# A change to a kernel

A Trainium2 kernel in raw Bass. Each change is traced through the code before it is run; then its result is given, and at the end why.

## The inputs

From the reference program:

~~~python
D_MODEL = 1024
BATCH = 1
SEQ = 512
DEPTH = 1
CHUNK = 64
MAX_STREAM_CHUNKS = 64
POOL_WINDOWS = (2, 4, 8, 16)
POOL_GROUPS = len(POOL_WINDOWS)
D_POOL = D_MODEL // 2
POOL_GW = D_POOL // POOL_GROUPS
D_CONV = D_MODEL // 2
CONV_WIDTH = 31
N_HEADS = 8
QK_NOPE = 64
QK_ROPE = 32
V_HEAD = 64
Q_LORA = 384
KV_LORA = 256
ROPE_THETA = 10000.0
Q_BLOCK = 128
N_BRANCH = 3
OFF_CONV = D_POOL
OFF_Q = OFF_CONV + 2 * D_CONV
OFF_KV = OFF_Q + Q_LORA
OFF_KR = OFF_KV + KV_LORA
OFF_GATE = OFF_KR + QK_ROPE
D_IN = OFF_GATE + N_BRANCH * D_MODEL
IN_SPLITS = (OFF_CONV, OFF_Q, OFF_KV, OFF_KR, OFF_GATE)
N_EXPERTS = 16
N_GROUPS = 4
EXPERTS_PER_GROUP = N_EXPERTS // N_GROUPS
TOPK_GROUPS = 1
TOP_K = 2
D_EXPERT = 512
MOE_BLOCK = 128
D_PLE = 256
DEEPNORM_ALPHA = (2 * DEPTH) ** 0.25
DEEPNORM_BETA = (8 * DEPTH) ** -0.25
LN_EPS = 1e-5
RMS_EPS = 1e-6
DEPTH_2 = 2
N_EVEN = (DEPTH_2 + 1) // 2
N_ODD = DEPTH_2 // 2
ALPHA = (2 * DEPTH_2) ** 0.25
BETA = (8 * DEPTH_2) ** -0.25
def setup_inputs(seed=0):
    out = dict(first_inputs(seed))
    for name, value in second_inputs(seed + 1).items():
        if name != "x":
            out[name + "_2"] = value
    return out
def setup_inputs(seed=0):
    import zlib
    import numpy as np
    out = dict(_drawn_inputs(seed))
    spreads = {}
    factors = {'conv_ln_b': 3.173,
     'q_norm_g': 5.097,
     'kv_norm_g': 4.255,
     'ssm_conv_b_2': 8.0,
     'ssm_d_2': 3.714,
     'ssm_norm_g_2': 8.0,
     'ffn_conv_b_2': 8.0}
    for name, (base, spread) in spreads.items():
        noise = np.random.default_rng([zlib.crc32(name.encode()), seed]).standard_normal(out[name].shape)
        drawn = base * np.exp(spread * noise) if base else spread * noise
        out[name] = jnp.asarray(drawn.astype(out[name].dtype))
    for name, factor in factors.items():
        out[name] = (out[name] * factor).astype(out[name].dtype)
    return out
~~~

## The kernel

This version passes the check below. Parts that the changes do not touch are left out, as marked.

~~~python
from contextlib import ExitStack
import numpy as np
import concourse.bass as bass
from concourse import mybir
F32 = mybir.dt.float32
I32 = mybir.dt.int32
ALU = mybir.AluOpType
ACT = mybir.ActivationFunctionType
AX = mybir.AxisListType
P = 128
S = 512
D = 1024
C8 = D // P
NT = S // P
# ... lines 15 to 32 left out
NEG = -1e30
TWO_PI = 2.0 * np.pi
# ... lines 35 to 39 left out
AUX = [("ln_in_0", 2), ("ln_in_1", 2), ("qrms", 1), ("kvrms", 1), ("uv", 4), ("poolw", 4), ("att", 4 * HEADS1), ("convln", 4), ("proj", 2), ("ln1", 5),
       ("logits", 2), ("xtok1", 9), ("count", 1), ("slots", 1), ("mout0", 4), ("ln2_0", 2), ("mout1", 4), ("ln2_1", 2),
       ("dt", 1), ("acst", 1), ("btok", 2), ("xtok", 8), ("cb", 2),
# ... lines 43 to 52 left out
A0, _ = starts(AUX, 1)
# ... lines 54 to 63 left out
CST = [("mean_d", 128), ("ln_eps", 1), ("rms_eps", 1), ("zero", 1), ("one", 1),
       ("ln_in_g", 8), ("ln_in_b", 8), ("ident", 128), ("ones", 128), ("mean_p", 128), ("mask_fox", 128), ("mask_mla", 128), ("mask_ssd", 128), ("invcnt", 64),
# ... lines 66 to 75 left out
SSM = dict(ZS=0, XBC=4096, Y=10240, SUMS=14336, T=18432, BT=18432, XDT=19456, ONE=23568, CB=25616, DT=26640,
           DTV=29712, DTE=30224, ACS=30736, TK=31248)
# ... lines 78 to 80 left out
class Count:
    def __init__(self, sem):
        self.sem, self.n, self.i, self.per = sem, 0, None, 0
    def inc(self, ins):
        ins.then_inc(self.sem, 1)
# ... lines 86 to 97 left out
def build(nc, w_stream, x, p, positions, par, cst, x_tok, y_slots, out):
    with ExitStack() as ctx:
        def sb(name, cols, dt=F32):
            return ctx.enter_context(nc.sbuf_tensor(name, [P, cols], dt))
        def sem(name):
            return ctx.enter_context(nc.semaphore(name))
        ring = sb("ring", NS * SLAB * P)
        Xt, Rt, SQt = sb("X", C8 * S), sb("R", C8 * S), sb("SQ", C8 * S)
        X, R, SQ = (t[:, :].rearrange("p (c s) -> p c s", s=S) for t in (Xt, Rt, SQt))
# ... lines 107 to 112 left out
        slab_full = [sem(f"slab_full{i}") for i in range(NS)]
        slab_used = sem("slab_used")
        e_full, e_used = [sem(f"e_full{i}") for i in range(ES // 2)], sem("e_used")
        e_mfull, e_afull, x_index, pool_waited = (
            sem(n) for n in ("e_mfull", "e_afull", "x_index", "pool_waited"))
        e_mout, e_aout = [sem(f"e_mout{i}") for i in range(4)], [sem(f"e_aout{i}") for i in range(4)]
        m_full, a_full = sem("m_full"), sem("a_full")
        m_out = [sem(f"m_out{i}") for i in range(4)]
        a_out = [sem(f"a_out{i}") for i in range(4)]
        first_loaded, raw_full, raw_scaled = sem("first_loaded"), sem("raw_full"), sem("raw_scaled")
        x_loaded = [sem(f"x_loaded{n}") for n in range(len(X_PARTS))]
        loaded, acs_stored = sem("loaded"), sem("acs_stored")
        acs_row = [sem(f"acs_row{n}") for n in range(4)]
        dve_step, act_step = sem("dve_step"), sem("act_step")
        ln_centred, ln_rstd, ln_scaled = sem("ln_centred"), sem("ln_rstd"), sem("ln_scaled")
        ln_squared, ln_done = sem("ln_squared"), sem("ln_done")
        r_centred, r_squared, r_sums, r_mean2, r_var, r_std, r_scaled, x_done = (
            sem(n) for n in ("r_centred", "r_squared", "r_sums", "r_mean2", "r_var", "r_std", "r_scaled", "x_done"))
        conv_in, pads_zero, pool_mixed, rope_q, k_rope, k_rope_in = (
            sem("conv_in"), sem("pads_zero"), sem("pool_mixed"), sem("rope_q"), sem("k_rope"), sem("k_rope_in"))
        att_q, att_v, att_masked, att_max, att_rs, att_prob = (
            sem(n) for n in ("att_q", "att_v", "att_masked", "att_max", "att_rs", "att_prob"))
        merged = sem("merged")
        b_full = [sem(f"b_full{n}") for n in range(2)]
        b_prod, b_copy, b_sum, b_out, b_weights, b_inputs = (
            sem(n) for n in ("b_prod", "b_copy", "b_sum", "b_out", "b_weights", "b_inputs"))
        routed, xtok_sent, experts_known, slots_split, table_known = (
            sem(n) for n in ("routed", "xtok_sent", "experts_known", "slots_split", "table_known"))
        tok_sum, y_filled, gate_done, r_early, in_gate = (
            sem(n) for n in ("tok_sum", "y_filled", "gate_done", "r_early", "in_gate"))
        half_summed, half_centred, half_squared, half_squares, half_scaled, half_done = (
            sem(n) for n in ("half_summed", "half_centred", "half_squared", "half_squares", "half_scaled", "half_done"))
        xg_loaded, yo_sent = [sem(f"xg_loaded{n}") for n in range(2)], [sem(f"yo_sent{n}") for n in range(2)]
# ... lines 146 to 153 stand in the diff
        f_e, f_ln, f_cum, f_rows, f_ones = (
            sem(n) for n in ("f_e", "f_ln", "f_cum", "f_rows", "f_ones"))
        out_done = sem("out_done")
        def pc(name, j=0, rows=slice(0, P)):
            if name in CST0:
                return cstt[rows, CST0[name] + j:CST0[name] + j + 1]
            return part[rows, PAR0[name] + j:PAR0[name] + j + 1]
        def column(i, per, base):
            return part[:, base:base + 1] if i is None else part[:, bass.ds(i * per + base, 1)]
        def pmat(name, k, w):
            return part[:, PAR0[name] + k * w:PAR0[name] + (k + 1) * w]
        def cm(name, w=P, rows=slice(0, P)):
            return cstt[rows, CST0[name]:CST0[name] + w]
        def ar(at, n, w=S, rows=slice(0, P)):
            return arena[rows, at:at + n * w].rearrange("p (c s) -> p c s", s=w)
        ident, ones, mean_p, mean_d = cm("ident"), cm("ones"), cm("mean_p"), cm("mean_d")
# ... lines 170 to 180 left out
        YG, MT = ar(_o["YG"], 2 * NT, D), ar(_o["MT"], 4, D)
# ... lines 182 to 205 left out
        LANE = ar(_o["SGB"], 2 * NT, P)
# ... lines 207 to 229 left out
        ZS, XBC, BT, CBS = ar(_s["ZS"], 8), ar(_s["XBC"], 12), ar(_s["BT"], 2), ar(_s["CB"], 2)
        XDT, DX, ROW = ar(_s["XDT"], 4, 1024), R[:, 0:6], ar(_s["ONE"], 4)
        YY = ar(_s["Y"], 16)
        DTB = ar(_s["DT"], 6)
        DT, DTE, ACS, TK = (arena[:, _s[n]:_s[n] + S] for n in ("DTV", "DTE", "ACS", "TK"))
# ... lines 235 to 237 left out
        EB, LB, MB, CSB = R[:, 0:2], R[:, 2:4], R[:, 4:6], R[:, 6:8]
# ... lines 239 to 321 left out
        ATT = {
# ... lines 323 to 348 left out
        RNORM = {name: dict(index=n, first=T0[stage] + {"wout": -4, "fout": -4, "sout": 4, "down0": -6, "down1": -6}.get(stage, 0), alpha=alpha)
# ... lines 350 to 360 left out
        HALF = (slice(0, H), slice(H, S))
# ... lines 362 to 397 left out
        SHIFT = Rt[:, 7 * S:7 * S + 4]
# ... lines 399 to 408 left out
        def a_ready(eng, t, i=None, per=0):
            eng.wait_ge(a_full, lin(i, per, t + 1))
        def m_read(eng, t, i=None, per=0):
            eng.wait_ge(m_out[t % 4], lin(i, per // 4, t // 4 + 1))
        def a_read(eng, t, i=None, per=0):
            eng.wait_ge(a_out[t % 4], lin(i, per // 4, t // 4 + 1))
# ... lines 415 to 426 left out
        def abank(t):
            return bank[4 + t % 4]
# ... lines 429 to 540 left out
        def _(pe):
# ... lines 542 to 601 left out
            def stats_of_sum(name, sem, mean, mean2, between=None):
                n, t = NORMS[name], A0[name]
                if n["ln"]:
                    a_read(pe, t - 4)
                    pe.wait_ge(sem, mean)
# ... lines 607 to 611 left out
                pe.wait_ge(sem, mean2)
# ... lines 613 to 1301 left out
            for g in range(2):
                t = A0["cb"] + g
                a_read(pe, t - 4)
                for c in range(NT):
                    cs = slice(c * P, (c + 1) * P)
# ... lines 1307 to 1310 left out
            for c in range(NT - 1):
                for g in range(2):
                    t = A0["state"] + 2 * c + g
                    pe.wait_ge(ssd_dx, 2 * c + g + 1)
# ... lines 1315 to 1320 left out
            for j in range(C8):
# ... lines 1322 to 1326 left out
                pe.wait_ge(ssd_m, 2 * j + 2)
                pe.wait_ge(ssd_e, 2 * j + 2)
                pe.wait_ge(ssd_prev, 4 * j + 4)
                for c in range(NT):
                    cs = slice(c * P, (c + 1) * P)
# ... lines 1332 to 1445 left out
        def _(act):
# ... lines 1447 to 1453 left out
            def normalise(name, between=None):
# ... lines 1455 to 1457 left out
                act.activation(STD[:, :], abank(t)[:, :], ACT.Sqrt, bias=cm(n["eps"], 1),
                               scale=1.0 / (n["c"] * P)).then_inc(a_out[t % 4], 1)
# ... lines 1460 to 1467 left out
            def square(name, m, h=0):
                cs = r_columns(name, m, h)
# ... lines 1470 to 1475 left out
                act.activation(square_of(m)[:, cs], R[:, m, cs], ACT.Square).then_inc(r_squared, 1)
            def deviation(name, h):
                n, t, cs = 2 * RNORM[name]["index"] + h, A0[name] + 1 + 2 * h, HALF[h]
                a_ready(act, t)
                act.activation(RSTD[:, cs], abank(t)[:, 0:H], ACT.Square).then_inc(r_mean2, 1)
                act.wait_ge(r_var, n + 1)
                act.activation(STD[:, cs], STD[:, cs], ACT.Sqrt, bias=cm("ln_eps", 1)).then_inc(r_std, 1)
            def scale_and_shift(name, h):
                for k in range(C8):
                    act.wait_ge(r_scaled, 16 * RNORM[name]["index"] + 8 * h + k + 1)
                    act.activation(X[:, k, HALF[h]], R[:, k, HALF[h]], ACT.Identity, bias=pc(name + "_b", k),
                                   scale=pc(name + "_g", k)).then_inc(x_done, 1)
# ... lines 1488 to 1503 left out
            def half_deviation(name, h):
                t = A0[f"{name}_{h}"] + 1
                a_ready(act, t)
                act.activation(STD[:, HALF[h]], abank(t)[:, 0:H], ACT.Sqrt, bias=cm("ln_eps", 1))\
                    .then_inc(a_out[t % 4], 1)
            def half_scale_and_shift(name, h):
                n = LN[name]
                at = 10 * n["index"] + 4 * n["halves"].index(h)
                for k in range(C8):
                    act.wait_ge(half_scaled, at + k // 2 + 1)
                    act.activation(X[:, k, HALF[h]], n["src"][:, k, HALF[h]], ACT.Identity, bias=pc(name + "_b", k),
                                   scale=pc(name + "_g", k)).then_inc(half_done, 1)
# ... lines 1516 to 1520 left out
            def attention(name, early, later=None, between=None):
                a = ATT[name]
                def exps(h, part, i=None):
                    for n in (2 * part, 2 * part + 1):
# ... lines 1525 to 1529 left out
                        act.activation(a["PR"][:, 4 * (h % 2) + q, 0:(q + 1) * P], mbank(t)[:, 0:(q + 1) * P], ACT.Exp,
                                       bias=stat[:, 16 + c:17 + c],
                                       accum_out=stat[:, c + 4:c + 5]).then_inc(m_out[t % 4], 1)
                def transposed(h, n, i=None):
                    t, at, w = transposed_tile(name, h, n), (0, 512, 896)[n], (512, 384, 384)[n]
                    a_ready(act, t, i, 8)
                    act.activation(a["PTS"][h % 2][:, at:at + w], abank(t)[:, 0:w], ACT.Copy).then_inc(a_out[t % 4], 1)
                def output(h, n, i=None):
# ... lines 1538 to 1540 left out
                    act.activation(o, abank(t)[:, 0:H], ACT.Copy).then_inc(a_out[t % 4], 1)
# ... lines 1542 to 1581 left out
            def in_deviation(h):
                t = IN_SQUARE[h]
                a_ready(act, t)
                act.activation(STD[:, HALF[h]], abank(t)[:, 0:H], ACT.Sqrt, bias=cm("ln_eps", 1))\
                    .then_inc(a_out[t % 4], 1)
# ... lines 1587 to 1590 left out
            for k in range(C8):
                act.wait_ge(x_loaded[max(k // 2 - 1, 0)], 16)
                act.activation(RAW[:, k, 0:H], X[:, k, HALF[0]], ACT.Identity, bias=cm("zero", 1),
                               scale=pc("ln_in_g", k)).then_inc(raw_scaled, 1)
# ... lines 1595 to 1601 left out
            for t in range(4):
                act.wait_ge(raw_full, t + 1)
                act.activation(SHIFT[:, t:t + 1], mbank(t)[:, H:H + 1], ACT.Copy).then_inc(raw_scaled, 1)
# ... lines 1605 to 1609 left out
            def gate(k):
                t = T0["in"] + 2 * k + 1
                act.wait_ge(half_scaled, 8 + k + 1)
                act.activation(MSG[:, k, HALF[0]], mbank(t)[:, HALF[0]], ACT.Sigmoid,
                               bias=SHIFT[:, 2 * k + 1:2 * k + 2])
# ... lines 1615 to 1617 left out
            act.activation(SIN, RT[:, 0], ACT.Sin, bias=cm("zero", 1)).then_inc(act_step, 1)
            act.activation(COS, RT[:, 1], ACT.Sin, bias=cm("zero", 1)).then_inc(act_step, 1)
            step.n = 2
            def first_copy(stage, p, i=None):
# ... lines 1622 to 1625 left out
                act.activation(b, a, ACT.Copy).then_inc(st_copy, 1)
            def copies(stage, p, i=None, behind=None, begun=False):
# ... lines 1628 to 1633 left out
                act.activation(PROD[stage], e, ACT.Copy).then_inc(st_copy, 1)
# ... lines 1635 to 1639 left out
                act.activation(c, b, ACT.Copy).then_inc(st_copy, 1)
# ... lines 1641 to 1660 left out
            act.activation(UP[:, 3, 16:16 + S], mbank(t)[:, :], ACT.Copy).then_inc(m_out[t % 4], 1)
# ... lines 1662 to 1685 left out
            def split_heads(dst, t, j, scale):
                m_ready(act, t)
                act.activation(dst[0:64, 2 * j], mbank(t)[0:64, :], ACT.Copy, scale=scale).then_inc(act_step, 1)
# ... lines 1689 to 1694 left out
            def latent_values():
                for k in range(4):
                    t = A0["uv"] + k
                    a_ready(act, t)
                    act.activation(ATT["att"]["V"][:, k], abank(t)[:, :], ACT.Copy).then_inc(a_out[t % 4], 1)
            def pooled_chunks():
                for g in range(4):
                    t = A0["poolw"] + g
                    a_ready(act, t)
                    act.activation(ZB[:, g], abank(t)[:, :], ACT.Identity, bias=cm("zero", 1),
                                   scale=pc("pool_scale", g)).then_inc(a_out[t % 4], 1)
# ... lines 1706 to 1710 left out
            def gate_outputs(p):
# ... lines 1712 to 1717 left out
                g, bias = 2 * (p % 2), [pc("b_gate", 2 * p + n) for n in range(2)]
                outputs("gates", p, GS[:, g], GS[:, g + 1], fn=ACT.Sigmoid, bias1=bias[0], bias2=bias[1])
                act.wait_ge(st_sum, st_at("sum", "gates", p, 2))
                act.activation(GS[:, g + 1, H:S], GS[:, g + 1, H:S], ACT.Sigmoid, bias=bias[1]).then_inc(gate_done, 1)
            def branch_copy(p, q):
# ... lines 1723 to 1725 left out
                if q == 1:
                    if j:
                        act.wait_ge(b_out, 4 * j - 1)
                    act.activation(b, a, ACT.Copy).then_inc(b_copy, 1)
                elif q == 2:
                    if j:
                        act.wait_ge(b_sum, 2 * j)
                    act.activation(BPROD, e, ACT.Copy).then_inc(b_copy, 1)
                else:
                    if j:
                        act.wait_ge(b_out, 4 * j)
                    act.activation(c, b, ACT.Copy).then_inc(b_copy, 1)
# ... lines 1738 to 1744 left out
            def logits_out(h):
                t = A0["logits"] + h
                a_ready(act, t)
                for r in (0, 32, 64, 96):
                    ins = act.activation(LOGITS[r:r + 16, HALF[h]], abank(t)[r:r + 16, 0:H], ACT.Copy)
                ins.then_inc(a_out[t % 4], 1)
            def first_logits_out():
                act.activation(stat[:, 52:53], cm("one", 1), ACT.Sigmoid, bias=cm("zero", 1))
# ... lines 1753 to 1758 left out
            def x_by_token(first, last):
                for n in range(first, last):
                    t, q, half = xtok_tile(n), n // 2, n % 2
                    a_ready(act, t)
                    act.activation(XTK[:, q, half * S:(half + 1) * S], abank(t)[:, :], ACT.Copy)\
                        .then_inc(a_out[t % 4], 1)
# ... lines 1765 to 1771 left out
            def ple_gate(m, h=0):
                t, cs = pg_tile(m, h), HALF[h] if m >= 6 else slice(0, S)
                m_ready(act, t)
                act.activation(PG[:, m, cs], mbank(t)[:, 0:cs.stop - cs.start], ACT.Sigmoid).then_inc(m_out[t % 4], 1)
# ... lines 1776 to 1783 left out
            def hidden(b, i=None):
                t = actt_tile(b)
                ea_ready(act, t, i)
                act.activation(ACTT, abank(t)[:, :], ACT.Copy).then_inc(e_aout[t % 4], 1)
            def first_half_out(b, i=None):
# ... lines 1789 to 1792 left out
                act.activation(YO[:, b % 2, 0:S], ebank(t)[:, :], ACT.Copy).then_inc(e_mout[t % 4], 1)
# ... lines 1794 to 1817 left out
            def log1p_in(b, src_tile, bias):
                t = A0[src_tile]
                a_ready(act, t)
                act.activation(b[0:16, 0], abank(t)[0:16, :], ACT.Identity, bias=pc(bias, 0, slice(0, 16)))
                act.activation(b[0:16, 2], abank(t)[32:48, :], ACT.Copy)
                act.activation(b[0:16, 3], abank(t)[64:80, :], ACT.Copy)
                act.activation(b[0:16, 5], abank(t)[96:112, :], ACT.Copy).then_inc(a_out[t % 4], 1)
            def log1p_exp(b, n):
                act.wait_ge(dt_ln, 2 * n + 1)
                act.activation(b[0:16, 2], b[0:16, 1], ACT.Exp, scale=-1.0).then_inc(dt_e, 1)
# ... lines 1828 to 1830 left out
            def to_ends():
                act.wait_ge(dte, 1)
                for c in range(NT):
                    last = ACS[0:16, (c + 1) * P - 1:(c + 1) * P]
                    ins = act.activation(DTE[0:16, c * P:(c + 1) * P], ACS[0:16, c * P:(c + 1) * P], ACT.Exp,
                                         bias=last, scale=-1.0)
                ins.then_inc(a_neg, 1)
            def xbc_silu(t):
                act.wait_ge(xbc_conv, 4 + t + 1)
                act.activation(XBC[:, t], XA[:, t % 4], ACT.Silu, bias=pc("ssm_conv_b", t)).then_inc(xbc_done, 1)
# ... lines 1841 to 1843 left out
            act.activation(stat[0:16, 50:51], pc("a_log", 0, slice(0, 16)), ACT.Exp).then_inc(a_neg, 1)
            for n in range(4):
                act.wait_ge(st_prod, ST["s_in"]["prod"] + n + 1)
                act.activation((IN1, IN2)[n % 2][:, n // 2], st_bank("s_in", n)[:, :], ACT.Copy).then_inc(st_out, 1)
# ... lines 1848 to 1860 left out
                copies("s_in", 12 + q)
                if q:
                    xbc_silu(2 * q - 2)
                    xbc_silu(2 * q - 1)
                n = 2 * (q % 2)
                free = (xbc_conv, 4 + 2 * max(q - 1, 0))
                outputs("s_in", 12 + q, XP[:, n, 3:3 + S], XP[:, n + 1, 3:3 + S], free1=free, free2=free)
            for m in range(4):
                copies("s_in", 18 + m)
                if m == 0:
                    xbc_silu(10)
                    xbc_silu(11)
                else:
                    z_silu(m - 1)
                outputs("s_in", 18 + m, ZS[:, 2 * m], ZS[:, 2 * m + 1], fn=ACT.Silu)
# ... lines 1876 to 1902 stand in the diff
            normalise("grms0")
            act.wait_ge(sc_y, 8)
            squares("grms1")
            normalise("grms1")
            residual_norm("lnm0")
            def ffn(layer, after):
                stage = f"up{layer}"
                def silu(p, i):
                    k = 2 * ((p + 1) % 2) + 1
                    act.wait_ge(ffn_conv, lin(i, 4, 48 * layer + 4 + 2 * p))
                    act.activation(TF[:, k], TF[:, k], ACT.Silu).then_inc(ffn_silu, 1)
                def pair(p, i):
                    copies(stage, p, i)
                    silu(p, i)
# ... lines 1917 to 1920 left out
                for n in range(2):
                    act.wait_ge(st_prod, ST[stage]["prod"] + n + 2)
                    act.activation(FP[:, n, 2:2 + S], st_bank(stage, 2 + n)[:, :], ACT.Copy).then_inc(st_out, 1)
# ... lines 1924 to 1939 left out
            def heads_of(j, cs, v):
                for h in range(2):
                    ins = act.activation(QK[0:64, 2 * j + h, cs], v[64 * h:64 * h + 64, :], ACT.Copy,
                                         scale=ATT["fatt"]["scale"] if j < C8 else 1.0)
                ins.then_inc(st_out, 1)
            for j in range(2):
                act.wait_ge(st_prod, ST["fqk"]["prod"] + j + 2)
                heads_of(j, slice(0, S), st_bank("fqk", 2 + j))
            for p in range(1, C8):
# ... lines 1949 to 1958 left out
                if p < 4:
                    act.wait_ge(st_sum, st_at("sum", "fqk", p, 2))
                    v = QK[0:64, 4 * p + 2:4 * p + 4, HALF[1]]
                    act.activation(v, v, ACT.Copy, scale=ATT["fatt"]["scale"])
# ... lines 1963 to 1966 left out
            def value_copies(n, g, t):
                a, e, b, c = (value_bank(t, m) for m in range(4))
                act.wait_ge(st_prod, value_at("prod", n, g, t))
                if n == 1:
                    act.activation(b, a, ACT.Copy).then_inc(st_copy, 1)
                if n == 2:
                    act.activation(VALUE_PROD[t], e, ACT.Copy).then_inc(st_copy, 1)
                if n == 3:
                    if t == 0:
                        act.wait_ge(st_out, value_at("out", 3, 0, 0) if g else st_at("out", "fqk", C8, 0))
                    act.activation(c, b, ACT.Copy).then_inc(st_copy, 1)
            def value_outputs(n, g, t):
                a, _, b, c = (value_bank(t, m) for m in range(4))
                act.wait_ge(st_prod, value_at("prod", (4, 6, 7)[n - 1], g, t))
                if n == 1:
                    act.activation(value_out(g, t, 0, 0), a, ACT.Copy).then_inc(st_out, 1)
                if n == 2:
                    act.activation(value_out(g, t, 1, 0), b, ACT.Copy).then_inc(st_out, 1)
                if n == 3:
                    act.activation(value_out(g, t, 0, 1), c, ACT.Copy).then_inc(st_out, 1)
# ... lines 1987 to 2007 left out
        def _(dve):
# ... lines 2009 to 2011 left out
            def norm_dve(name, between=None, behind=None):
                n = NORMS[name]
                t = A0[name]
                if n["ln"]:
                    a_ready(dve, t)
# ... lines 2017 to 2022 left out
                    dve.engine_nop().then_inc(a_out[t % 4], 1)
# ... lines 2024 to 2045 left out
            def attention(name, around=None, behind=None):
# ... lines 2047 to 2070 left out
                def transposed(h, i=None):
                    t = transposed_tile(name, h, 1)
                    a_ready(dve, t, i, 8)
                    dve.tensor_copy(a["PTS"][h % 2][:, 512:896], abank(t)[:, 0:384]).then_inc(a_out[t % 4], 1)
# ... lines 2075 to 2151 left out
            def residual_norm(name, last_gate=None):
# ... lines 2153 to 2156 left out
                def shift(m):
# ... lines 2158 to 2164 left out
                    else:
                        ins.then_inc(a_out[t0 % 4], 1)
                def add_tile(m, h):
                    cs = r_columns(name, m, h)
# ... lines 2169 to 2174 left out
                def add_sum(m, h):
                    cs = r_columns(name, m, h)
# ... lines 2177 to 2179 left out
                def add_square(m, h):
                    cs = r_columns(name, m, h)
# ... lines 2182 to 2188 left out
                def variance(h):
                    t, cs = t0 + 2 + 2 * h, HALF[h]
                    a_ready(dve, t)
                    dve.wait_ge(r_mean2, 2 * index + h + 1)
                    dve.tensor_tensor(STD[:, cs], abank(t)[:, 0:H], RSTD[:, cs], ALU.subtract).then_inc(r_var, 1)
                    dve.wait_ge(r_var, 2 * index + h + 1)
                    dve.engine_nop().then_inc(a_out[t % 4], 1)
                def centre_chunk(k, h):
                    t, cs = t0 + 1 + 2 * h, HALF[h]
# ... lines 2198 to 2200 left out
                    else:
                        ins.then_inc(a_out[t % 4], 1)
# ... lines 2203 to 2217 left out
                def eight_by_units(stage):
# ... lines 2219 to 2285 left out
                    dve.tensor_tensor(R[:, 7], R[:, 7], abank(t0)[:, :], ALU.subtract).then_inc(a_out[t0 % 4], 1)
# ... lines 2287 to 2405 left out
            def half_centre(name, h):
# ... lines 2407 to 2412 left out
                dve.engine_nop().then_inc(a_out[t % 4], 1)
# ... lines 2414 to 2444 left out
            def in_centred(h, n):
                dve.wait_ge(half_centred, C8 + n)
                dve.engine_nop().then_inc(a_out[IN_MEAN[h] % 4], 1)
# ... lines 2448 to 2529 left out
            dve.tensor_scalar(RT[:, 0], A, cm("sign", 1), None, ALU.mult).then_inc(rope_q, 1)
# ... lines 2531 to 2628 left out
            def merge(n):
# ... lines 2630 to 2638 left out
                dve.tensor_tensor(RT[:, m % 2], abank(t)[:, :], g, ALU.mult).then_inc(a_out[t % 4], 1)
# ... lines 2640 to 2783 left out
            dve.tensor_reduce(RANK.rearrange("p (q e) -> p q e", e=16), parts[:, :, 0:16, :], AX.X, ALU.add)\
                .then_inc(a_out[t % 4], 1)
# ... lines 2786 to 2886 left out
            dve.scalar_tensor_tensor(out=by_tile(DEST), in0=each_tile(WSTART), scalar=float(P), in1=place_in,
                                     op0=ALU.mult, op1=ALU.add).then_inc(a_out[t % 4], 1)
# ... lines 2889 to 2930 left out
            dve.tensor_tensor(MAP, MAPPED, cm("iota", NB), ALU.add).then_inc(table_known, 1)
# ... lines 2932 to 2950 left out
            dve.engine_nop().then_inc(a_out[t % 4], 1)
# ... lines 2952 to 2988 left out
            def ple(m, h=0):
                cs = slice(0, S) if m < 4 else HALF[h]
# ... lines 2991 to 3010 left out
            def ln2_add(h):
                sync()
                t = A0[f"mout{h}"]
                for j in range(4):
                    a_ready(dve, t + j)
                    dve.tensor_tensor(pairs(R, j, h), pairs(R, j, h),
                                      abank(t + j)[:, :].rearrange("p (k s) -> p k s", s=H), ALU.add)\
                        .then_inc(a_out[(t + j) % 4], 1)
# ... lines 3019 to 3080 left out
            def time_steps():
# ... lines 3082 to 3089 left out
                for c in range(NT):
                    cs = slice(c * P, (c + 1) * P)
                    ins = dve.tensor_tensor_scan(ACS[0:16, cs], ones[0:16, :], ab[:, cs], 0.0, ALU.mult, ALU.add)
                ins.then_inc(dte, 1)
# ... lines 3094 to 3155 left out
                dve.wait_ge(xbc_conv, 4 + 2 * q + 2)
            for m in range(4):
                shared_sums("s_in", 18 + m, ZS[:, 2 * m + 1, H:S], more=m < 3)
            a_read(dve, A0["acst"])
            for c in range(NT):
                for g in range(2):
                    t = A0["xtok"] + 2 * c + g
                    a_ready(dve, t)
                    src = abank(t)[:, :].rearrange("p (h f) -> p h f", f=64)
                    def by_head(n):
                        a = 64 * n + 16 * c + 8 * g
                        return TK[:, a:a + 8].rearrange("p (h o) -> p h o", o=1).to_broadcast([P, 8, 64])
                    if c < NT - 1:
                        dve.tensor_tensor(DX[:, 2 * c + g].rearrange("p (h f) -> p h f", f=64), src, by_head(2),
# ... lines 3170 to 3175 stand in the diff
                a_read(dve, A0["state"] + n)
            def finish_pair(j):
                t = pair_tile(j)
                a_ready(dve, t)
                dve.scalar_tensor_tensor(out=YY[:, 8 + j], in0=XBC[:, j], scalar=pc("ssm_d", j), in1=abank(t)[:, :],
                                         op0=ALU.mult, op1=ALU.add).then_inc(a_out[t % 4], 1)
# ... lines 3182 to 3196 stand in the diff
                    a_ready(dve, pair_tile(j - 1))
# ... lines 3198 to 3204 stand in the diff
                                                 scalar=EB[:, h % 2, (c + 1) * P - 1:(c + 1) * P],
                                                 in1=SQ[:, 2 * c + g, f], op0=ALU.mult, op1=ALU.add)\
                            .then_inc(ssd_prev, 1)
                        dve.wait_ge(ssd_prev, 2 * h + c)
                if j < 4:
                    t = T0["sout"] + j
                    m_ready(dve, t)
                    dve.scalar_tensor_tensor(out=FIRST[:, j], in0=X[:, 4 + j], scalar=ALPHA2, in1=mbank(t)[:, :],
                                             op0=ALU.mult, op1=ALU.add).then_inc(m_out[t % 4], 1)
            norm_dve("grms0")
            finish_pair(C8 - 2)
            finish_pair(C8 - 1)
            norm_dve("grms1", lambda: add_squares("grms1").then_inc(sc_y, 1))
            for n in range(4):
# ... lines 3219 to 3279 left out
            def forgetting():
# ... lines 3281 to 3285 left out
                for c in range(NT):
                    cs = slice(c * P, (c + 1) * P)
                    init = ab[:, c * P - 1:c * P] if c else 0.0
                    step.inc(dve.tensor_tensor_scan(ab[:, cs], ones[0:16, :], x_[:, cs], init, ALU.mult, ALU.add))
# ... lines 3290 to 3320 left out
            for p in range(1, C8):
# ... lines 3322 to 3327 left out
                for h in range(2):
                    r = slice(64 * h, 64 * h + 64)
# ... lines 3330 to 3374 left out
        def _(pool):
# ... lines 3376 to 3471 left out
            def row_to_all(h):
                pool.dma_start(ROW[:, h % 4], acs_rows[h:h + 1].to_broadcast([P, S])).then_inc(acs_row[h % 4], 16)
            pool.wait_ge(dte, 1)
# ... lines 3475 to 3479 left out
            for h in range(SSM_H):
                pool.wait_ge(ssd_u, h + 1)
                if h >= 2:
                    a_ready(pool, pair_tile(h // 2 - 1))
                pool.tensor_tensor(CSB[:, h % 2], EB[:, h % 2], XBC[:, 10 + h // 8], ALU.mult).then_inc(ssd_e, 1)
                if 1 <= h < SSM_H - 3:
                    pool.wait_ge(ssd_l, h)
                    row_to_all(h + 3)
                pool.wait_ge(ssd_e, h + 1)
# ... lines 3489 to 3508 left out
def _pair(w, col1, col2, padded=True):
    u, g = _blocks(w, [col1]), _blocks(w, [col2])
    none = [np.zeros((P, P), np.float32)] * (4 - len(u) // 2) if padded else []
    return g[0::2] + none + u[1::2] + none + u[0::2] + none + g[1::2] + none
def _stream(a):
    w_in = a["w_in"][0]
    off = np.cumsum([0, 512, 512, 512, QL, KVL, ROPE])
    kr = w_in[:, off[5]:off[6]]
    krs = np.concatenate([kr[:, 16:], kr[:, :16]], 1)
# ... lines 3518 to 3524 left out
    b += _pair(np.concatenate([kr] * 4 + [krs] * 4, 1), 0, P) + _pair(w_in, P, 2 * P)
    uq = a["w_uq"][0].reshape(QL, HEADS1, NOPE + ROPE)
    b += _tiles(uq[:, :, :NOPE].reshape(QL, -1))
    for r in range(2):
        rope = uq[:, 4 * r:4 * r + 4, NOPE:]
        b += _tiles(rope.reshape(QL, -1)) + _tiles(np.concatenate([rope[..., 16:], rope[..., :16]], -1).reshape(QL, -1))
# ... lines 3531 to 3582 left out
    out = np.empty((rows, P, SLAB, P), np.float32)
    for n, x in enumerate(b):
        out[n // SLAB, :, n % SLAB] = x
    e = slice(SLAB0["ple"], SLAB0["ple"] + 12 * EXPERTS)
    out[e] = out[e].reshape(-1, 2, P, SLAB * P).transpose(0, 2, 1, 3).reshape(-1, P, SLAB, P)
    return out.reshape(rows, P, SLAB * P)
def _params(a):
    part = np.zeros((P, NPAR), np.float32)
    def put(name, v):
        part[:v.shape[0], PAR0[name]:PAR0[name] + v.shape[1]] = v
# ... lines 3593 to 3596 left out
    put("b_gate", col(a["b_gate"][0][[0, 2, 1]].reshape(-1)))
    for name, key in (("pool_scale", "pool_scale"), ("conv_b", "conv_b"), ("conv_ln_g", "conv_ln_g"),
# ... lines 3599 to 3601 left out
        put(name, col(a[key][0]))
    put("conv_dw", taps(a["conv_dw"][0]))
    put("sc_conv", taps(a["sc_conv_w_2"][0]))
    put("ssm_conv", taps(a["ssm_conv_w_2"][0]))
    put("ssm_d", col(np.repeat(a["ssm_d_2"][0], SSM_P)))
    for i in range(2):
        put(f"ffn_conv{i}", taps(a["ffn_conv_w_2"][i]))
        put(f"ffn_b{i}", col(a["ffn_conv_b_2"][i]))
        for k, key in (("lnm", "ln_mix"), ("lnf", "ln_ffn")):
            put(f"{k}{i}_g", col(a[f"{key}_g_2"][i]))
            put(f"{k}{i}_b", col(a[f"{key}_b_2"][i]))
    put("dt_bias", a["ssm_dt_bias_2"][0][:, None])
    put("a_log", a["ssm_a_log_2"][0][:, None])
    put("b_f", a["fox_b_f_2"][0][:, None])
    put("router_bias", np.broadcast_to(a["router_bias"], (P, EXPERTS)))
    def rows(w):
        return w.reshape(-1, P, w.shape[1]).transpose(1, 0, 2).reshape(P, -1)
    put("router", rows(a["w_router"]))
    put("w_dt", rows(a["sc_ssm_w_in_2"][0][:, 4 * D + 1536:]))
    put("w_f", rows(a["fox_w_in_2"][0][:, 3 * D:]))
    put("pool_w", a["pool_w"][0].transpose(1, 0, 2).reshape(P, -1))
    return part
def _constants(a):
    c = np.zeros((P, NCST), np.float32)
    q, k = np.meshgrid(np.arange(P), np.arange(P), indexing="ij")
    def put(name, v):
        c[:, CST0[name]:CST0[name] + v.shape[1]] = v
    for name in ("ln_in_g", "ln_in_b"):
        put(name, a[name].reshape(-1, P).T)
    put("ident", np.eye(P))
    put("ones", np.ones((P, P)))
    put("mean_p", np.full((P, P), 1.0 / P))
# ... lines 3634 to 3640 stand in the diff
    put("iota", np.broadcast_to(np.arange(NB + 1), (P, NB + 1)))
    t = np.arange(NB)
    for name, v in (("above", [P * j + o for o in (0, HP) for j in range(4)]),
                    ("turn", np.where(t % 2, 1, -1)), ("even", 1 - t % 2), ("saved", 2 * np.where(t % 2, 1, -1) - t // 2)):
        put(name, np.broadcast_to(np.asarray(v, np.float32), (P, len(v))))
    put("tokens", np.arange(P)[:, None] + P * np.arange(NT)[None, :] - S)
    j = np.arange(P) % 16
    put("invfreq", (np.float32(10000.0) ** (-(2 * j).astype(np.float32) / np.float32(ROPE)))[:, None])
    put("sign", np.where(np.arange(P) % 32 < 16, -1.0, 1.0)[:, None])
    for name, v in (("ln_eps", 1e-5), ("rms_eps", 1e-6), ("zero", 0.0), ("one", 1.0)):
        put(name, np.full((P, 1), v))
    return c
def kernel(**inputs):
    from concourse import bacc
    from concourse.bass_utils import run_bass_kernel_spmd
    a = {k: np.asarray(v) for k, v in inputs.items()}
    cst = _constants(a)
    arrays = {
        "w_stream": _stream(a),
        "x_t": np.ascontiguousarray(a["x"][0].T),
        "p_t": np.ascontiguousarray(a["p"][0, 0].T),
        "positions": np.ascontiguousarray(np.broadcast_to(a["positions"][0], (P, S))),
# ... lines 3663 to 3672 left out
    return np.ascontiguousarray(np.asarray(r.results[0]["out_t"]).T)[None]
~~~

## The check

Each version is built for the chip and then run in the instruction-level simulator with its race detector on. The run must end, and the outputs must be finite and agree with the reference within bounds. A version can fail by a data race, a semaphore race, a deadlock, NaN or inf, wrong values, a read of memory that it has not written, or a refusal by the build. The simulator fills memory that was never written with NaN and refuses most reads of bytes that still belong to an earlier tile. The race detector takes semaphore waits and drains, with what follows from them, as order. Queue order serves between TensorE's matmuls and transposes, except in the row-tile case below; on another engine it does not order a compute instruction's write after an earlier compute instruction's read, whatever the distance. It also counts as data races, when nothing orders them, two engines on one PSUM bank and 32-partition quadrant, reads included; two matmuls from different row tiles of one tiling mode into one bank and quadrant; and two Pool instructions in which different Q7 cores both read or both write the same 16 partitions, the cores being counted from each operand's start partition. A wait on an engine's compute instruction covers its earlier compute instructions. Most reads of SBUF or PSUM bytes last written under another tensor's name are refused, padding included.

## Change 1, to the kernel above

~~~diff
--- before.py
+++ after.py
@@ -146,8 +146,8 @@
         yg_loaded = [sem(f"yg_loaded{n}") for n in range(2 * NT)]
         sc_in, sc_y, xbc_conv, xbc_done, dt_e, dt_ln, a_neg, dt_ready = (
             sem(n) for n in ("sc_in", "sc_y", "xbc_conv", "xbc_done", "dt_e", "dt_ln", "a_neg", "dt_ready"))
-        ssd_dx, ssd_prev, ssd_l, ssd_e, ssd_m, ssd_d, ssd_u, dte = (
-            sem(n) for n in ("ssd_dx", "ssd_prev", "ssd_l", "ssd_e", "ssd_m", "ssd_d", "ssd_u", "dte"))
+        ssd_dx, ssd_prev, ssd_l, ssd_e, ssd_m, ssd_u, dte = (
+            sem(n) for n in ("ssd_dx", "ssd_prev", "ssd_l", "ssd_e", "ssd_m", "ssd_u", "dte"))
         ffn_conv, ffn_g, ffn_silu = sem("ffn_conv"), sem("ffn_g"), sem("ffn_silu")
         st_prod, st_copy, st_sum, st_out, st_weights, st_inputs = (
             sem(n) for n in ("st_prod", "st_copy", "st_sum", "st_out", "st_weights", "st_inputs"))
@@ -1876,27 +1876,30 @@
             z_silu(3)
             t = A0["acst"]
             a_ready(act, t)
+            act.activation(TK[:, 192:256], abank(t)[:, 0:64], ACT.Copy, scale=-1.0)
             act.activation(TK[:, 0:192], abank(t)[:, 0:192], ACT.Copy).then_inc(a_out[t % 4], 1)
             for g in range(2):
                 t = A0["btok"] + g
                 a_ready(act, t)
                 act.activation(BT[:, g], abank(t)[:, :], ACT.Copy).then_inc(a_out[t % 4], 1)
-            for g in range(2):
-                t = A0["cb"] + g
-                a_ready(act, t)
-                act.activation(CBS[:, g], abank(t)[:, :], ACT.Copy).then_inc(a_out[t % 4], 1)
             for n in range(6):
                 t = A0["state"] + n
                 a_ready(act, t)
                 act.activation(SQ[:, n], abank(t)[:, :], ACT.Copy).then_inc(a_out[t % 4], 1)
+            a_read(act, A0["acst"])
             for h in range(SSM_H):
                 if h >= 2:
                     act.wait_ge(ssd_e, h - 1)
                     act.wait_ge(ssd_prev, 2 * (h - 2) + 2)
                 act.wait_ge(acs_row[h % 4], 16 * (h // 4 + 1))
                 act.activation(EB[:, h % 2], ROW[:, h % 4], ACT.Exp).then_inc(ssd_u, 1)
-                act.wait_ge(ssd_d, 4 * h + 4)
-                act.activation(LB[:, h % 2], LB[:, h % 2], ACT.Exp).then_inc(ssd_l, 1)
+                if h >= 2:
+                    act.wait_ge(ssd_m, h - 1)
+                for c in range(NT):
+                    cs = slice(c * P, (c + 1) * P)
+                    ins = act.activation(LB[:, h % 2, cs], ROW[:, h % 4, cs], ACT.Exp,
+                                         bias=TK[:, 192 + 16 * c + h:193 + 16 * c + h])
+                ins.then_inc(ssd_l, 1)
                 if h == 13:
                     act.wait_ge(sc_y, 4)
                     squares("grms0")
@@ -3170,6 +3173,13 @@
                                           ALU.mult).then_inc(ssd_dx, 1)
                     dve.tensor_tensor(XDT[:, c, g * 512:g * 512 + 512].rearrange("p (h f) -> p h f", f=64), src,
                                       by_head(1), ALU.mult).then_inc(a_out[t % 4], 1)
+            for g in range(2):
+                t = A0["cb"] + g
+                a_ready(dve, t)
+                dve.tensor_tensor(CBS[:, g].rearrange("p (c s) -> p c s", s=P),
+                                  abank(t)[:, :].rearrange("p (c s) -> p c s", s=P),
+                                  cm("mask_ssd").rearrange("p (c s) -> p c s", c=1).to_broadcast([P, NT, P]),
+                                  ALU.mult).then_inc(a_out[t % 4], 1)
             a_read(dve, A0["cb"])
             a_read(dve, A0["cb"] + 1)
             for n in range(6):
@@ -3182,15 +3192,6 @@
                 a_read(dve, t)
                 dve.tensor_tensor(YY[:, 8 + j], YY[:, 8 + j], ZS[:, j], ALU.mult).then_inc(sc_y, 1)
             for j in range(C8):
-                for h in (2 * j, 2 * j + 1):
-                    dve.wait_ge(acs_row[h % 4], 16 * (h // 4 + 1))
-                    for c in range(NT):
-                        cs = slice(c * P, (c + 1) * P)
-                        if h >= 2 and c == 0:
-                            dve.wait_ge(ssd_m, h - 1)
-                        dve.scalar_tensor_tensor(out=LB[:, h % 2, cs], in0=ROW[:, h % 4, cs],
-                                                 scalar=TK[:, 16 * c + h:16 * c + h + 1], in1=cm("mask_ssd"),
-                                                 op0=ALU.subtract, op1=ALU.add).then_inc(ssd_d, 1)
                 if 0 < j < C8 - 1:
                     finish_pair(j - 1)
                 if j == C8 - 1:
@@ -3198,7 +3199,8 @@
                 for h in (2 * j, 2 * j + 1):
                     g = h // 8
                     dve.wait_ge(ssd_l, h + 1)
-                    dve.tensor_tensor(MB[:, h % 2], LB[:, h % 2], CBS[:, g], ALU.mult).then_inc(ssd_m, 1)
+                    dve.scalar_tensor_tensor(out=MB[:, h % 2], in0=LB[:, h % 2], scalar=1.0, in1=CBS[:, g],
+                                             op0=ALU.min, op1=ALU.mult).then_inc(ssd_m, 1)
                     f = slice((h % 8) * 64, (h % 8) * 64 + 64)
                     for c in (1, 2):
                         dve.scalar_tensor_tensor(out=SQ[:, 2 * c + g, f], in0=SQ[:, 2 * (c - 1) + g, f],
@@ -3634,7 +3636,7 @@
     put("mean_d", np.full((P, P), 1.0 / D))
     put("mask_fox", np.where(k <= q, 0, NEG))
     put("mask_mla", np.where(k // 64 <= q // 64, 0, NEG))
-    put("mask_ssd", np.where(q <= k, 0, NEG))
+    put("mask_ssd", np.where(q <= k, 1, 0))
     put("invcnt", np.broadcast_to(np.concatenate([1.0 / np.minimum(np.arange(16) + 1, w) for w in POOL_W]), (P, 64)))
     put("before", np.where(q < k, 1.0, 0.0))
     put("lane", np.broadcast_to(np.arange(P) - P, (P, P)))
~~~

### Trace

**Step 1, hunks.**
1. The semaphore `ssd_d` disappears.
2. ACT, `acst`: a new copy `TK[:, 192:256]` = minus the first 64 columns of the PSUM tile.
3. ACT: the `cb` evacuation is removed, `a_read(act, A0["acst"])` is added, and `LB` is written directly as four Exp activations per head from `ROW` with bias from `TK`, after a wait on `ssd_m`.
4. DVE: the `cb` evacuation arrives there, multiplied by `mask_ssd`, into `CBS`.
5. DVE: the `LB` subtraction loop goes, with its `acs_row` and `ssd_m` waits.
6. DVE: `MB` becomes min(LB, 1) * CBS.
7. `mask_ssd` turns from 0/NEG to 1/0.

**Step 2, removed name.** Does anything printed still use `ssd_d`? Its increment was in the removed DVE loop and its only printed wait, `act.wait_ge(ssd_d, 4 * h + 4)`, goes too. The diff leaves no printed user.

**Step 3, new TK columns.** `TK` is a 512-column slice of the arena, so 192:256 lies inside it. Columns 0:192 serve `by_head(1)` (from 64) and `by_head(2)` (from 128), and the old scalar (0:64). The new columns do not overlap them. The source `abank(t)[:, 0:64]` was already evacuated, so it is written. The bank is released by the second activation, whose `a_out` increment covers the earlier negated copy. PE therefore cannot overwrite the bank under the first read.

The readers are ACT's own bias operands, columns 192+16c+h: h=0,c=0 gives 192; h=15,c=3 gives 255. ScalarE order alone does not make a same-engine read-after-write safe, as the Trainium skill's "VectorE: DVE Perf Modes" page also measures for a `scale` operand. The line `a_read(act, A0["acst"])` waits for the increment after both copies, which closes it. That lane's later increments only raise a value that first reaches the threshold through `acst`.

**Step 4, tile counters for cb.** Let `dt` be tile d. Then acst=d+1, btok=d+2,d+3, xtok=d+4..d+11, cb=d+12,d+13. The state tiles' place in AUX is left out; they are taken to follow from d+14. Each cb tile still gets exactly one `a_out[t % 4]` increment, now by DVE. PE has `a_read(pe, t - 4)` before cb, so cb0 follows the read of xtok 4 (d+8). State's bank wait is in left-out lines, but it counts the same semaphore and value whichever engine increments.

Could ACT now evacuate state 0 while DVE reads cb0? State 0 is at d+14 and cb0 at d+12, different banks modulo 4. State 2 at d+16 reuses cb0's bank and needs its release. No collision follows from the printed lines.

**Step 5, start-up deadlock.** DVE finishes eight xtok tiles, then waits for cb0 and cb1, then state 0..5. PE makes cb after xtok and before state. ACT waits for state without holding back cb. State needs `ssd_dx`, incremented by DVE before cb. No engine waits backwards. BT's write on ACT still precedes `btok`'s release.

**Step 6, CBS operands.** `CBS[:, g]` is 512 columns viewed [128,4,128], PSUM in0 has the same view, and the mask is [128,1,128] broadcast to [128,4,128]. There is one PSUM input, and the output is fp32 SBUF. CBS spans 25616..26640, directly after ROW's 23568+2048=25616 and before DT. Older ACT accesses are covered by DVE's earlier `a_read(dve, A0["acst"])`. DVE later reads CBS only after the retained `a_read(dve, A0["cb"])` and `+ 1`, now its own completions. The read-after-write has a wait.

**Step 7, first LB writes over DX.** LB is `R[:, 2:4]` and DX is `R[:, 0:6]`. ACT now writes LB at h=0 where DVE used to. Could PE still read DX? ACT has passed `a_ready(act, t)` for all six state tiles, so those matmuls are complete, and the DVE writes of DX precede them through `ssd_dx`. The hazard is ordered.

**Step 8, LB reuse.** At h=2, ACT waits `ssd_m >= 1`, which is MB(0) complete, and rewrites LB slot 0. At h=9 it waits 8: MB(7) done, slot 1. At h=15 it waits 14: MB(13) done. That also orders the two ACT writes through DVE's `ssd_l` wait. The last of four activations increments `ssd_l` once, so DVE's `h + 1` sees all quarters. EB's older waits (`ssd_e`, `ssd_prev`) remain.

**Step 9, ROW reuse.** Pool at h=1 waits `ssd_l >= 1` and overwrites slot 0 with row 4. ACT's five reads of row 0 (EB and four LB) are all covered by that increment. At h=12 it waits 12 and loads row 15 into slot 3, after head 11. DVE no longer reads ROW, so its lost `acs_row` wait protects nothing printed. EB on DVE remains covered because `ssd_l` follows the EB activation on ACT.

**Step 10, steady-state cycle.** ACT(h) needs MB(h-2), row h and the EB releases. DVE at j first runs `finish_pair(j - 1)`, needing `ssd_m` 2j, `ssd_e` 2j and `ssd_prev` 4j, all from earlier heads. Row h is sent by Pool at h-3. At h=13, ACT waits `sc_y` 4, supplied by `finish_pair(3)` at DVE j=4, whose inputs are heads 0..7. No cycle appears. The destination of `squares("grms0")` is left out; ACT now holds MB(11) and ssd_prev 24 instead of the stronger ssd_d 56. The missing part is `finish_pair(4)` and `finish_pair(5)`-side work; `sc_y >= 4` covers the YY chunks 8..11 that grms0 needs.

**Step 11, mask direction and arithmetic.** Partition q is the source token, column k the target, as before: q<=k kept. ACT computes exp(ROW - acs_q), the same difference. For kept positions ACS falls with time, so the exponent is at most 0 and min with 1 changes nothing beyond rounding at the diagonal. For q>k the product is min(...)*0 = 0, as exp(-1e30) gave. `MB` uses an immediate scalar and two SBUF inputs of 128 partitions, legal.

**Step 12, overflow.** For q>k the exponent is positive, up to the decay summed over 127 steps. Above about 88, Exp gives +inf in LB. Does it spread? `op0=ALU.min` with 1.0 makes it 1 before the multiply by 0, so no inf*0. LB has no other printed reader. Whether inf arises depends on `ssm_a_log_2` and dt, whose draws are not printed; the stated check demands finite outputs. A refusal of an intermediate inf would be the remaining failure.

**Step 13, other mask users.** Printed code reads `mask_ssd` only in the removed loop and the new multiply.

**Step 14, weighing.** No race, deadlock or wrong mask follows. The riskiest new access is ACT writing LB over DX and over DVE's unread head, closed by `a_ready(act, t)` on state and `act.wait_ge(ssd_m, h - 1)`. The transient inf in LB is the main doubt, with E as its letter. The forecast is that this version passes.

Verdict before the run: it passes the check (chance of passing: 69 in 100).

### Result

The version produced NaN or inf.

~~~text
NonfiniteError: dt.float32@arena_set+24336:[[32768, 128], [1, 128]]_acted has 276 nonfinite elements, 1.6845703125%
~~~

## Trying a fix

Step 12 found it: offset 24336 = 23568 + 512 + 256 is ROW slot 1, quarter 2, the Exp's input, and 276 of 128 × 128 results are nonfinite. The min on DVE comes too late; ACT must clamp the difference before Exp, keeping the subtraction off DVE.

~~~diff
--- before.py
+++ after.py
@@ -147,6 +147,6 @@
         sc_in, sc_y, xbc_conv, xbc_done, dt_e, dt_ln, a_neg, dt_ready = (
             sem(n) for n in ("sc_in", "sc_y", "xbc_conv", "xbc_done", "dt_e", "dt_ln", "a_neg", "dt_ready"))
-        ssd_dx, ssd_prev, ssd_l, ssd_e, ssd_m, ssd_u, dte = (
-            sem(n) for n in ("ssd_dx", "ssd_prev", "ssd_l", "ssd_e", "ssd_m", "ssd_u", "dte"))
+        ssd_dx, ssd_prev, ssd_l, ssd_e, ssd_m, ssd_d, ssd_u, dte = (
+            sem(n) for n in ("ssd_dx", "ssd_prev", "ssd_l", "ssd_e", "ssd_m", "ssd_d", "ssd_u", "dte"))
         ffn_conv, ffn_g, ffn_silu = sem("ffn_conv"), sem("ffn_g"), sem("ffn_silu")
         st_prod, st_copy, st_sum, st_out, st_weights, st_inputs = (
@@ -1877,5 +1877,4 @@
             t = A0["acst"]
             a_ready(act, t)
-            act.activation(TK[:, 192:256], abank(t)[:, 0:64], ACT.Copy, scale=-1.0)
             act.activation(TK[:, 0:192], abank(t)[:, 0:192], ACT.Copy).then_inc(a_out[t % 4], 1)
             for g in range(2):
@@ -1898,7 +1897,9 @@
                 for c in range(NT):
                     cs = slice(c * P, (c + 1) * P)
-                    ins = act.activation(LB[:, h % 2, cs], ROW[:, h % 4, cs], ACT.Exp,
-                                         bias=TK[:, 192 + 16 * c + h:193 + 16 * c + h])
-                ins.then_inc(ssd_l, 1)
+                    ins = act.activation(LB[:, h % 2, cs], ROW[:, h % 4, cs], ACT.Relu,
+                                         bias=TK[:, 16 * c + h:16 * c + h + 1], scale=-1.0)
+                ins.then_inc(ssd_d, 1)
+                act.wait_ge(ssd_d, h + 1)
+                act.activation(LB[:, h % 2], LB[:, h % 2], ACT.Exp, scale=-1.0).then_inc(ssd_l, 1)
                 if h == 13:
                     act.wait_ge(sc_y, 4)
~~~

Relu of acs - ROW is never negative, so Exp with scale -1.0 stays at or below about 1. Kept entries retain their difference. The wait on `ssd_d` orders Exp after all four Relus; `ssd_l` still rises once per head and covers the ROW reads. The negated columns of TK have no reader left and go. The main risk is a race that the first failure hid, around `squares("grms0")`, whose destination is left out. Chance of passing: 80 in 100.

The patched version passed the check.

The run confirms the clamp and that the waits around it suffice; the patched version was not run on a chip. The patch cures the fault: Exp no longer gets a positive argument. The subtraction stays on ACT. Given up are the negated copy in `TK`, the removal of `ssd_d`, and the single pass from `ROW` to `LB`: a whole-width Exp now follows the four Relus. `op0=ALU.min` with 1.0 is left without a needed effect.

## Why change 1 failed

The check lists "NaN or inf" as a failure without limiting it to outputs, and the message names an activation's result, so an inf on the way fails even where a later min removes it. Before the change the DVE loop added NEG from `mask_ssd` ahead of Exp, so masked entries became 0.

On a chip, not run, the arithmetic min(inf, 1) * 0 gives 0, so likely only the checker objects.

The trace in hindsight. Step 12 reached the place, computed the threshold "Above about 88", and then left open whether "a refusal of an intermediate inf" would follow, resting on "the stated check demands finite outputs".

The size of the decay was left as unknown. Its draw is indeed not printed, but overflow needs only an average decay of about 0.7 per token over 127 steps, and the clamp at 1.0 itself shows that LB was expected to exceed 1. Step 12 said that the exponent is positive for q > k, and Step 11 had recalled that the old kernel gave exp(-1e30) there. Step 14 called the inf the main doubt and still forecast a pass.

Step 10 misnames what the new waits at h=13 drop: `finish_pair(4)` runs before MB(10), so `ssd_m` 12 still covers it, and `finish_pair(5)` comes after the subtraction loop of j=6, so the former `ssd_d` 56 did not cover it either. With `ssd_prev` 24, which covers DVE's work through j=5, the new waits drop only the subtractions of heads 12 and 13, and the change removes those. The patched version keeps these waits on DVE; its own `ssd_d` counts Relus on ACT.

To carry over. When a change moves a mask or clamp from before an Exp to after it, bound the Exp argument over the masked entries too, and count an inf in the intermediate as a failure where the check watches values on the way, even if a later min and zero would remove it.
